# A change to a kernel

A Trainium2 kernel in raw Bass. Each change is traced through the code before it is run; then its result is given, and at the end why.

## The inputs

From the reference program:

~~~python
D_MODEL = 1024
BATCH = 1
SEQ = 512
DEPTH = 1
DEC_BATCH = 8
DEC_SEQ = 1
PAST_LEN = 256
PAGE_SIZE = 128
SSD_EXPAND = 2
D_INNER = SSD_EXPAND * D_MODEL
SSD_HEAD_DIM = 64
SSD_HEADS = D_INNER // SSD_HEAD_DIM
SSD_GROUPS = 4
SSD_HPG = SSD_HEADS // SSD_GROUPS
SSD_STATE = 128
SSD_CONV = 4
SSD_CONV_DIM = D_INNER + 2 * SSD_GROUPS * SSD_STATE
SSD_CHUNK = 128
NSA_HEADS = 16
NSA_KV_HEADS = 4
NSA_GQ = NSA_HEADS // NSA_KV_HEADS
NSA_HEAD_DIM = 64
CMP_LEN = 32
CMP_STRIDE = 16
CMP_RATIO = CMP_LEN // CMP_STRIDE
CMP_HIDDEN = 2 * NSA_HEAD_DIM
SEL_BLOCK = 64
SEL_TOPN = 16
SEL_FORCE = 1.0e4
WINDOW = 512
QUERY_BLOCK = 128
MEM_TOKENS = 256
MEM_HEADS = 4
MEM_HEAD_DIM = 256
D_FF = 2816
FFN_CONV = 3
ROPE_THETA = 10000.0
EPS = 1e-6
N_BRANCH = 3
IN_SIZES = (D_INNER, SSD_CONV_DIM, SSD_HEADS, NSA_HEADS * NSA_HEAD_DIM,
            6 * NSA_KV_HEADS * NSA_HEAD_DIM, 3 * NSA_HEADS, MEM_HEADS * MEM_HEAD_DIM,
            N_BRANCH * D_MODEL)
D_IN_PROJ = sum(IN_SIZES)
~~~

The reference program's inputs, by name, type and shape:

~~~text
x_prompt: float32 [1, 512, 1024]
x_sample: float32 [8, 1, 1024]
cache_nsa_cmp_k: float32 [1, 20, 128, 4, 64]
cache_nsa_cmp_v: float32 [1, 20, 128, 4, 64]
cache_nsa_sel_k: float32 [1, 20, 128, 4, 64]
cache_nsa_sel_v: float32 [1, 20, 128, 4, 64]
state_nsa_win_k: float32 [1, 8, 256, 4, 64]
state_nsa_win_v: float32 [1, 8, 256, 4, 64]
state_ssd_conv: float32 [1, 8, 3, 3072]
state_ssd: float32 [1, 8, 32, 64, 128]
cache_mem_k: float32 [1, 8, 256, 4, 256]
cache_mem_v: float32 [1, 8, 256, 4, 256]
state_ffn_conv: float32 [1, 8, 2, 5632]
page_table: int32 [8, 2]
mem_prompt: float32 [1, 256, 1024]
norm_mix: float32 [1, 1024]
w_in: float32 [1, 1024, 11856]
b_merge: float32 [1, 3, 1024]
ssd_conv_w: float32 [1, 4, 3072]
ssd_conv_b: float32 [1, 3072]
ssd_dt_bias: float32 [1, 32]
ssd_a_log: float32 [1, 32]
ssd_d: float32 [1, 32]
ssd_norm: float32 [1, 2048]
w_ssd_o: float32 [1, 2048, 1024]
nsa_q_norm: float32 [1, 64]
nsa_k_norm: float32 [1, 3, 64]
cmp_k_pe: float32 [1, 32, 64]
cmp_k_w1: float32 [1, 2048, 128]
cmp_k_w2: float32 [1, 128, 64]
cmp_v_pe: float32 [1, 32, 64]
cmp_v_w1: float32 [1, 2048, 128]
cmp_v_w2: float32 [1, 128, 64]
w_nsa_o: float32 [1, 1024, 1024]
mem_norm: float32 [1, 1024]
w_mem_kv: float32 [1, 1024, 2048]
mem_q_norm: float32 [1, 256]
mem_k_norm: float32 [1, 256]
w_mem_o: float32 [1, 1024, 1024]
w_out: float32 [1, 1024, 1024]
norm_ffn: float32 [1, 1024]
w_up: float32 [1, 1024, 5632]
ffn_conv_w: float32 [1, 3, 5632]
ffn_conv_b: float32 [1, 5632]
w_down: float32 [1, 2816, 1024]
~~~

## The kernel

This version passes the check below. Parts that the changes do not touch are left out, as marked.

~~~python
from contextlib import ExitStack
import numpy as np
import concourse.bass as bass
from concourse import mybir
F32 = mybir.dt.float32
F32R = mybir.dt.float32r
I32 = mybir.dt.int32
ACT = mybir.ActivationFunctionType
ALU = mybir.AluOpType
AX_X = mybir.AxisListType.X
P = 128
D_MODEL = 1024
SEQ = 512
DEC = 8
COLS = SEQ + DEC
PAST = 256
PAGE = 128
PAGES = PAST // PAGE
KC = D_MODEL // P
TT = SEQ // P
D_INNER = 2048
DI = D_INNER // P
SSD_HEADS = 32
# ... lines 24 to 29 left out
HEADS = 16
KV = 4
GQ = HEADS // KV
HD = 64
CMP_LEN = 32
CMP_STRIDE = 16
NCP = SEQ // CMP_STRIDE - 1
NCS = PAST // CMP_STRIDE - 1
# ... lines 38 to 45 left out
ROWS = DEC * HEADS
DIAG = P + HEADS
PROMPT = slice(0, SEQ)
SAMPLE = slice(SEQ, COLS)
class Order:
    def __init__(self, eng, sem):
        self.eng, self.sem, self.base, self.n = eng, sem, 0, 0
# ... lines 53 to 55 left out
    def settle(self):
        self.eng.wait_ge(self.sem, self.base + self.n)
    def enter(self, i, per, first=0):
# ... lines 59 to 63 left out
class Stage:
    taken = []
    def __init__(self, nc, ctx):
        self.nc, self.ctx = nc, ctx
    def sb(self, name, shape, dt=F32):
        return self.ctx.enter_context(self.nc.sbuf_tensor(name, shape, dt))
    def ps(self, name, shape):
        return self.ctx.enter_context(self.nc.psum_tensor(name, shape, F32))
    def sem(self, name):
        sem = self.nc.alloc_semaphore(name)
        Stage.taken.append(sem)
        return sem
    @staticmethod
    def retire_semaphores(nc):
        nc.clear_and_free_semaphores(Stage.taken)
        Stage.taken.clear()
        nc.all_engine_barrier()
# ... lines 81 to 89 left out
    def __init__(self, s, name, w_dram, raw=None, rings_of=None):
        self.w, self.kin, self.tiles = w_dram, w_dram.shape[2], w_dram.shape[0]
# ... lines 92 to 98 left out
        self.landed = [s.sem(f"{name}_landed{u}") for u in range(2)]
        self.high, self.low, self.used = s.sem(name + "_high"), s.sem(name + "_low"), s.sem(name + "_used")
        self.begun = False
    def begin(self, block, rings_from=None):
        @block.sync
        def _(sp):
            if rings_from is not None:
                sp.wait_ge(rings_from.low, rings_from.total)
            for b in range(2):
                self.load_piece(sp, 0, b)
        @block.gpsimd
        def _(pool):
            for b in range(2):
                self.write_low_of(pool, 0, b)
# ... lines 113 to 118 left out
    def load_piece(self, sp, i, b):
        t, j = b // self.per, b % self.per
        n = self.chunks(j)
        src = self.w[bass.ds(i * 2 + t, 1), :, j * KC:j * KC + n].rearrange("a p k m -> (a p) k m")
        sp.dma_start(self.raw[:, b % 2, 0:n], src).then_inc(self.landed[b % 2], 16)
    def chunks(self, j):
        return min(KC, self.kin - j * KC)
    def load(self, sp):
        for b in range(2 if self.begun else 0, 2 * self.per):
            if b >= 2:
                sp.wait_ge(self.low, b - 1)
            self.load_piece(sp, 0, b)
        with sp.Fori(1, self.tiles // 2) as i:
            for b in range(2 * self.per):
                sp.wait_ge(self.low, i * (2 * self.per) + (b - 1))
                self.load_piece(sp, i, b)
# ... lines 135 to 159 left out
    def multiply(self, pe, i, b, out, x, chunk, parts, start=True, stop=True):
# ... lines 161 to 189 left out
        block = ctx.enter_context(nc.Block())
        names = [n for n in c if n in d]
        @block.sync
        def _(sp):
            for n in range(2):
                half = slice(n * KC // 2, (n + 1) * KC // 2)
                sp.dma_start(x[:, half, :], d["x"][:, half, :]).then_inc(loaded, 16)
            for n in names:
                sp.dma_start(c[n][:], d[n]).then_inc(loaded, 16)
            sp.wait_ge(loaded, 16 * (2 + len(names)))
# ... lines 200 to 206 left out
        squared, summed, scaled = s.sem(name + "_squared"), s.sem(name + "_summed"), s.sem(name + "_scaled")
        act_order, normed, high, low = (s.sem(name + x) for x in ("_act", "_normed_k", "_high", "_low"))
        landed = s.sem(name + "_landed")
        block = ctx.enter_context(nc.Block())
# ... lines 211 to 213 left out
            def _(sp):
                for n in range(4):
                    sp.dma_start(src[:, n * QUARTER:(n + 1) * QUARTER, :],
                                 src_dram[:, n * QUARTER:(n + 1) * QUARTER, :]).then_inc(landed, 16)
# ... lines 218 to 238 left out
        def _(pe):
            for k in range(chunks):
                pe.wait_ge(squared, k + 1)
                for n, part in enumerate(parts):
                    w = part.stop - part.start
                    mm = pe.matmul(total[:, n, 0:w], ones[:, :], sq[:, k % 2, part], start=k == 0,
                                   stop=k == chunks - 1)
                mm.then_inc(summed, 1)
# ... lines 247 to 276 left out
        dve_order, stored, silu_done = s.sem("ssd_dve"), s.sem("ssd_stored"), s.sem("ssd_silu_done")
        block = ctx.enter_context(nc.Block())
        @block.sync
        def _(sp):
            steps.load(sp)
            sp.dma_start(conv_s[:], d["ssd_state_conv"]).then_inc(state_landed, 16)
            w.load(sp)
            sp.wait_ge(silu_done, XBC)
            sp.dma_start(d["out_p_conv"], tails[:]).then_inc(stored, 16)
            sp.dma_start(d["out_s_conv"], conv_s[:]).then_inc(stored, 16)
            sp.wait_ge(stored, 32)
        @block.gpsimd
        def _(pool):
            w.write_low(pool)
# ... lines 291 to 379 left out
        self.both = s.sb("dt_both", [H, 2, DEC])
# ... lines 381 to 388 left out
        self.dve_order, self.act_order, self.pe_order, self.ready, self.exped, self.expand_landed = (
            s.sem("dt_" + n) for n in ("dve", "act", "pe", "ready", "exped", "expand_landed"))
        self.expand = scratch
    def load(self, sp):
        sp.dma_start(self.expand, self.d["expand"]).then_inc(self.expand_landed, 16)
    def dve_all(self, dve):
        H = SSD_HEADS
        c, dt_raw, dxs, both, dtar, dts, dta = self.c, self.dt_raw, self.dxs, self.both, self.dtar, self.dts, self.dta
# ... lines 397 to 399 left out
        act_order, pe_order, ready, exped = self.act_order, self.pe_order, self.ready, self.exped
# ... lines 401 to 455 left out
        for n, src in enumerate((self.dts, self.dta)):
# ... lines 457 to 462 left out
        rows = self.dtar[:, :, 0, :]
# ... lines 464 to 475 left out
def scan(nc, d, c, xbct, zt, dxs, dtr, ec, wend, cdec, negcum, cumt, scratch):
    W = HPG * HEAD_P
    XC = W // P
    HC = DI // 2
# ... lines 480 to 515 left out
        turned, gained, gated, dve_order, made_r = (s.sem("sc_" + x) for x in (
            "turned", "gained", "gated", "dve", "made_r"))
        diag_ready, on_rows, outer, stepped, read_out = (s.sem("sc_" + x) for x in (
            "diag_ready", "on_rows", "outer", "stepped", "read_out"))
        landed, stored = [s.sem(f"sc_landed{u}") for u in range(TT)], [s.sem(f"sc_stored{u}") for u in range(TT)]
        sample_x, prompt_stored = s.sem("sc_sample_x"), s.sem("sc_prompt_stored")
        block = ctx.enter_context(nc.Block())
# ... lines 523 to 531 left out
            def copy(g, k):
                pos = slice(k * P, (k + 1) * P)
                pool.tensor_copy(bc[:, k % 2, 0, :], at(xbct, g + DI)[:, pos])
                pool.tensor_copy(bc[:, k % 2, 1, :], at(xbct, g + (DI + GROUPS))[:, pos])
                pool.tensor_copy(xs[:, k % 2], xbct[:, bass.ds(g * XC, XC), pos]).then_inc(copied, 1)
# ... lines 537 to 544 left out
                    ins = pool.tensor_tensor(diag[:, k % 2, n], c["ident"][:].unsqueeze(1).broadcast_to([P, G2, P]),
                                             xbct[:, first:first + G2, col].broadcast_to([P, G2, P]), ALU.mult)
# ... lines 547 to 769 left out
def gain_and_square(nc, c, zt, split, r, following):
    with ExitStack() as ctx:
# ... lines 772 to 774 left out
        squared, summed, act_order, gained, high, low = (s.sem("gn_" + x) for x in (
            "squared", "summed", "act", "gained", "high", "low"))
        block = ctx.enter_context(nc.Block())
# ... lines 778 to 796 left out
        def _(pe):
            for k in range(DI):
                pe.wait_ge(squared, k + 1)
                for m, part in enumerate(HALF_PARTS):
                    mm = pe.matmul(total[:, m, 0:HALF], c["ones"][:], sq[:, k % 2, part], start=k == 0,
                                   stop=k == DI - 1)
                mm.then_inc(summed, 1)
        @block.vector
        def _(dve):
            def split_chunk(k):
                dve.wait_ge(high, k + 1)
                dve.tensor_tensor(split[:, 1, k, :], zt[:, k, :], split[:, 0, k, :].bitcast(F32),
                                  ALU.subtract).then_inc(low, 1)
# ... lines 810 to 818 left out
def merge_branch(nc, d, c, name, n, w, src, kin, h, mixed, r, following=None):
    with ExitStack() as ctx:
# ... lines 821 to 824 left out
        pg = s.ps(name + "_pg", [P, 2, 2, 512])
        po = s.ps(name + "_po", [P, 2, 2, 512])
        gated, evacuated, dve_order, high, low = (s.sem(name + x) for x in (
            "_gated", "_evacuated", "_dve", "_src_high", "_src_low"))
        block = ctx.enter_context(nc.Block())
        @block.sync
        def _(sp):
            w.load(sp)
        @block.gpsimd
        def _(pool):
            w.write_low(pool)
        @block.tensor
        def _(pe):
            with pe.Fori(0, KC // 2) as i:
                for u in range(2):
# ... lines 840 to 842 left out
                    if whole:
                        pe.wait_ge(low, kin)
# ... lines 845 to 848 left out
        def _(act):
            act.preload_act_table(ACT.Sigmoid)
            bias = c["b_merge"][:, n * KC:(n + 1) * KC]
# ... lines 852 to 854 left out
            def turn(i, last):
                for u in range(2):
# ... lines 857 to 860 left out
                    act.activation(halves(gate[:, u, :]), pg[:, u, :, 0:HALF], ACT.Sigmoid,
                                   bias=bias[:, bass.ds(t, 1)]).then_inc(gated, 1)
# ... lines 863 to 884 left out
        if following is not None:
            following.begin(block)
NQ = HEADS // 2
NR = NQ + KV
CK, CV, SV = NR, NR + 2, NR + 4
# ... lines 890 to 896 stand in the diff
        sq = s.sb("nq_sq", [P, COLS])
        r = s.sb("nq_r", [P, COLS])
        n = s.sb("nq_n", [P, 2, COLS])
        t2 = s.sb("nq_t2", [P, COLS])
# ... lines 901 to 903 left out
        evacuated, stored, squared, summed, logged, scaled, normed, turned = (s.sem("nq_" + x) for x in (
# ... lines 905 to 907 left out
        block = ctx.enter_context(nc.Block())
        def turns(eng, turn):
            turn(0, (1,), (), False)
            with eng.Fori(1, NR // 2) as i:
                turn(i, (0, 1), (0, 1), False)
            turn(NR // 2, (0,), (0, 1), False)
            with eng.Fori(NR // 2 + 1, w.tiles // 2 - 1) as i:
                turn(i, (), (), False)
# ... lines 916 to 922 stand in the diff
            sp.dma_start(d["out_cmp"], qk[:, CK:CK + 4, :]).then_inc(stored, 16)
            sp.dma_start(d["out_v"], vt[:]).then_inc(stored, 16)
            sp.wait_ge(stored, 48)
        @block.gpsimd
        def _(pool):
            w.write_low(pool)
        @block.tensor
        def _(pe):
            def turn(i, norm, rotate, last):
                for u in range(2):
# ... lines 933 to 935 left out
                    if u in norm:
# ... lines 937 to 939 left out
                        mm.then_inc(summed, 1)
                    if u in rotate:
# ... lines 942 to 944 left out
                        mm.then_inc(turned, 1)
            turns(pe, turn)
        @block.scalar
        def _(act):
            act.preload_act_table_set("natural_log_exp_and_others")
            w.write_first(act)
            for name, table in tables.items():
                act.dma_start(table[:], d[name]).then_inc(tables_landed, 16)
            def turn(i, norm, rotate, last):
                for u in range(2):
                    t = i * 2 + u
                    if u in norm:
                        act.wait_ge(evacuated, t + 2)
                        act.activation(sq[:], at(qk, t - 1), ACT.Square).then_inc(squared, 1)
                    w.write_ahead(act, i, u, last)
                    if u in norm:
                        act.wait_ge(summed, t)
                        if rotate:
                            act.wait_ge(normed, t - 1)
                        act.activation(halves(r[:]), pss[:, :, 0:HALF], ACT.Ln, scale=1.0 / HD,
                                       bias=c["eps"][:, 0:1]).then_inc(logged, 1)
                        act.wait_ge(logged, t)
                        act.activation(r[:], r[:], ACT.Exp, scale=-0.5).then_inc(scaled, 1)
            turns(act, turn)
        @block.vector
        def _(dve):
            dve.memset(t2[:], 0.0).then_inc(evacuated, 2)
            dve.wait_ge(tables_landed, 16 * len(tables))
# ... lines 973 to 979 left out
            def rotate_tile(t, u):
                dve.wait_ge(normed, t + 1)
                dve.tensor_tensor(at(qk, t), n[:, u, :], c["cos"][:], ALU.mult).then_inc(times_cos, 1)
                dve.wait_ge(turned, t + 1)
                dve.tensor_tensor(halves(t2[:]), prt[:, :, 0:HALF], halves(c["sin"][:]), ALU.mult).then_inc(times_sin, 1)
                dve.wait_ge(times_sin, t + 1)
                dve.tensor_tensor(at(qk, t), at(qk, t), t2[:], ALU.add).then_inc(rotated, 1)
# ... lines 987 to 995 left out
            with dve.Fori(1, NR // 2) as i:
                turn(i, (0, 1), (0, 1), False)
            turn(NR // 2, (0,), (0, 1), False)
            for dst, first, stop in ((qk, NR // 2 + 1, SV // 2), (vt, SV // 2, w.tiles // 2)):
# ... lines 1000 to 1197 stand in the diff
    GROUPS_T = [[2, 3], [1], [0]]
    EV = 1 + 2 * len(GROUPS_T)
    PARTS = 1 + TT
    with ExitStack() as ctx:
        s = Stage(nc, ctx)
        qs = s.sb("ap_qs", [P, 2, SEQ])
# ... lines 1204 to 1214 left out
        copied, scored, shifted, exped = (s.sem("ap_" + x) for x in ("copied", "scored", "shifted", "exped"))
        scaled, scaled_w, turned, evacuated = (s.sem("ap_" + x) for x in ("scaled", "scaled_w", "turned", "evac"))
        summed, written, dve_order, pool_ready, windows = (s.sem("ap_" + x) for x in (
            "summed", "written", "dve", "pool_ready", "windows"))
        table = s.sb("ap_table", [1, DEC * PAGES], I32)
        table_landed, pages_landed = s.sem("ap_table_landed"), s.sem("ap_pages_landed")
        block = ctx.enter_context(nc.Block())
# ... lines 1222 to 1229 left out
        def _(sp):
            sp.dma_start(table[:], d["page_table"]).then_inc(table_landed, 16)
            sp.wait_ge(table_landed, 16)
            for q in range(DEC):
                for g in range(PAGES):
                    page = sp.value_load(table[0:1, q * PAGES + g:q * PAGES + g + 1], min_val=0,
                                         max_val=d["pool_sel_k"].shape[0] - 1)
                    sp.dma_start(kt_sel[:, :, q, g * PAGE:(g + 1) * PAGE],
                                 d["pool_sel_k"][bass.ds(page, 1)].rearrange("a p k n -> (a p) k n")
                                 ).then_inc(pages_landed, 16)
# ... lines 1240 to 1242 left out
            sp.wait_ge(pages_landed, 16 * DEC * PAGES)
        @block.gpsimd
        def _(pool):
            def copy(g, ch):
                pool.tensor_copy(qs[:, ch, :], at(qk, g + ch * GQ)[:, PROMPT]).then_inc(copied, 1)
            def scale(g, u):
# ... lines 1249 to 1267 left out
        def _(pe):
            ident = c["ident"]
            def score(g, u, part, first=False):
                v = g * UNITS + u
                ch, half = u // 2, slice((u % 2) * HD, (u % 2 + 1) * HD)
                if part == 0:
                    if u % 2 == 0:
                        pe.wait_ge(copied, g * 2 + (ch + 1))
                    if not first:
                        pe.wait_ge(shifted, v * 5 - 4)
# ... lines 1278 to 1438 left out
        vt = s.sb("as_vt", [P, DEC, PAGES, KV * HD])
# ... lines 1440 to 1447 left out
        table = s.sb("as_table", [1, DEC * PAGES], I32)
# ... lines 1449 to 1456 left out
        table_landed, k_landed = s.sem("as_table_landed"), s.sem("as_k_landed")
        v_landed, vw_landed = s.sem("as_v_landed"), s.sem("as_vw_landed")
        pe_order, act_order, dve_order, pool_order = (s.sem("as_" + x) for x in ("pe", "act", "dve", "pool"))
        dve_steps, shift_ready = s.sem("as_dve_steps"), s.sem("as_shift_ready")
        PE_SEL_VALUES = 6
        block = ctx.enter_context(nc.Block())
# ... lines 1463 to 1476 left out
        def _(pool):
            pool.memset(qd[:], 0.0).then_inc(pool_order, 1)
            pool.memset(pd[:], 0.0).then_inc(pool_order, 1)
# ... lines 1480 to 1600 left out
MD = D_MODEL // MEM_HEADS
HALVES = MD // P
# ... lines 1603 to 1610 left out
        evacuated, stored = s.sem("mp_evacuated"), s.sem("mp_stored")
        block = ctx.enter_context(nc.Block())
        @block.sync
        def _(sp):
            w.load(sp)
            sp.wait_ge(evacuated, 2 + 2 * MC)
            sp.dma_start(d["out_mem_v"], mkv[:, MC:2 * MC, :]).then_inc(stored, 16)
            sp.wait_ge(stored, 16)
        @block.tensor
        def _(pe):
            for first, stop, x, parts in ((0, MC, mem, (slice(0, MEM),)), (MC, turns, h, HALF_PARTS)):
                with pe.Fori(first, stop) as i:
                    for u in range(2):
                        pe.wait_ge(evacuated, i * 2 + (u + 1))
                        w.multiply(pe, i, u, lambda n: pp[:, u, n, 0:parts[n].stop - parts[n].start], x, 0, parts)
        @block.scalar
        def _(act):
            w.write_first(act)
            def turn(i, last):
                for u in range(2):
                    w.write_ahead(act, i, u, last)
            tile_loop(act, 0, turns, turn)
# ... lines 1633 to 1655 left out
        pv = s.ps("mn_pv", [P, 2, 512])
        squared, summed, logged, scaled, normed = (s.sem("mn_" + x) for x in (
            "squared", "summed", "logged", "scaled", "normed"))
        stored, rows_done, rows_out = s.sem("mn_stored"), s.sem("mn_rows"), s.sem("mn_rows_out")
        block = ctx.enter_context(nc.Block())
# ... lines 1661 to 1712 left out
        def _(sp):
            sp.wait_ge(normed, MEM_HEADS)
            sp.dma_start(d["out_mem_k"], mk).then_inc(stored, 16)
            sp.wait_ge(stored, 16)
# ... lines 1717 to 1726 left out
        scored, shifted, exped, weighted, turned, evacuated, summed, written, dve_order = (s.sem("am_" + x) for x in (
            "scored", "shifted", "exped", "weighted", "turned", "evacuated", "summed", "written", "dve"))
        block = ctx.enter_context(nc.Block())
# ... lines 1730 to 1814 left out
        landed = [s.sem(f"sm_landed{u}") for u in range(slots)]
        used, pe_order, act_order, dve_order, zeroed = (s.sem("sm_" + x) for x in ("used", "pe", "act", "dve", "zeroed"))
        dve_steps, shift_ready = s.sem("sm_dve_steps"), s.sem("sm_shift_ready")
        block = ctx.enter_context(nc.Block())
        @block.gpsimd
        def _(pool):
            pool.memset(qd[:], 0.0).then_inc(zeroed, 1)
            pool.memset(wd[:], 0.0).then_inc(zeroed, 1)
        @block.sync
        def _(sp):
            for u in range(slots):
                sp.dma_start(ring[:, u], d["mem_kv"][u]).then_inc(landed[u], 16)
            with sp.Fori(0, 2 * DEC // slots - 1) as i:
                for u in range(slots):
                    sp.wait_ge(used, i * slots + (u + 1))
                    sp.dma_start(ring[:, u], d["mem_kv"][bass.ds(i * slots + (u + slots), 1)].rearrange(
                        "a p k n -> (a p) k n")).then_inc(landed[u], 16)
# ... lines 1832 to 1906 left out
        evacuated, stored, high, low, loaded = (s.sem(name + v) for v in (
            "_evacuated", "_stored", "_src_high", "_src_low", "_loaded"))
        block = ctx.enter_context(nc.Block())
        @block.sync
        def _(sp):
            if whole:
                sp.wait_ge(low, kin)
                sp.dma_start(dst[:], again).then_inc(loaded, 16)
            w.load(sp)
            if out is not None:
                sp.wait_ge(evacuated, 2 + KC)
                sp.dma_start(out, dst[:]).then_inc(stored, 16)
                sp.wait_ge(stored, 16)
        @block.gpsimd
        def _(pool):
            w.write_low(pool)
# ... lines 1923 to 1933 left out
        def _(act):
            w.write_first(act)
            if whole:
                high_of(act, src, x, kin, high)
            def turn(i, last):
                for u in range(2):
                    w.write_ahead(act, i, u, last)
            tile_loop(act, 0, KC // 2, turn)
# ... lines 1942 to 1954 left out
def expand_ffn(nc, d, c, h, act_t, w, following):
    with ExitStack() as ctx:
# ... lines 1957 to 1964 left out
        evacuated, convolved, silued, dve_order, state_landed, stored, made, high, low = (s.sem("up_" + x) for x in (
            "evacuated", "convolved", "silued", "dve", "state_landed", "stored", "made", "out_high", "out_low"))
        PER_HALF = 1 + 1 + (FCONV - 1) + 1 + 1 + 1
        TILE = 2 * PER_HALF - 1
        block = ctx.enter_context(nc.Block())
        @block.sync
        def _(sp):
            sp.dma_start(conv_s[:], d["ffn_state"]).then_inc(state_landed, 16)
            w.load(sp)
        @block.gpsimd
        def _(pool):
            w.write_low(pool)
        @block.tensor
        def _(pe):
            with pe.Fori(0, FC // 2) as i:
                for u in range(2):
                    pe.wait_ge(evacuated, i * 2 + (u + 1))
                    for m in range(2):
                        w.multiply(pe, i, 2 * u + m, lambda n: pp[:, u, m, n, 0:HALF], h, 0, HALF_PARTS)
# ... lines 1984 to 1988 left out
            def join(t, u):
                act.wait_ge(convolved, t + 3)
                act.activation(sil[:, u, :], acc[:, u, 0, :], ACT.Silu).then_inc(silued, 1)
                act.wait_ge(made, t + 1)
                act.copy(act_t[:, 0, bass.ds(t, 1), :].rearrange("p a n -> p (a n)"), sil[:, u, :]).then_inc(high, 1)
# ... lines 1994 to 2062 left out
        def _(sp):
            sp.wait_ge(low, FC)
            sp.dma_start(d["out_p_ffn"], tails[:]).then_inc(stored, 16)
            sp.dma_start(d["out_s_ffn"], conv_s[:]).then_inc(stored, 16)
            sp.wait_ge(stored, 32)
# ... lines 2068 to 2075 left out
NSA_CONSTANTS = {
# ... lines 2077 to 2087 left out
def build_layer(nc, d):
    both = (PROMPT, SAMPLE)
    Stage.taken.clear()
    with ExitStack() as whole:
# ... lines 2092 to 2094 left out
        mixed, gates_raw = top.sb("mixed", [P, KC, COLS]), top.sb("gates_raw", [3 * HEADS, COLS])
# ... lines 2096 to 2121 left out
        with ExitStack() as ctx:
            s = Stage(nc, ctx)
            ot = s.sb("ot", [P, KC, COLS])
            with ExitStack() as inner:
                s = Stage(nc, inner)
                nsa = {n: s.sb("c_" + n, shape) for n, shape in NSA_CONSTANTS.items()}
                qk = s.sb("qk", [P, SV, COLS])
                vr = s.sb("vr", [P, TT + 1, 2 * KV * HD])
                gates, gates_s = s.sb("gates", [P, TT, 3 * HEADS]), s.sb("gates_s", [ROWS, 3])
                kct, vcp, vcs = s.sb("kct", [P, CMP_P + CMP_S]), s.sb("vcp", [P, KV, HD]), s.sb("vcs", [P, KV, HD])
# ... lines 2132 to 2139 stand in the diff
            Stage.retire_semaphores(nc)
            w = SplitWeights(Stage(nc, ctx), "mn", d["w_nsa_merge"])
            merge_branch(nc, d, c, "mn", 1, w, ot, KC, h, mixed, None)
        with ExitStack() as late:
            w_out = SplitWeights(Stage(nc, late), "po", d["w_out"])
# ... lines 2145 to 2172 left out
def tiles(w):
# ... lines 2174 to 2177 left out
def constants():
    f = np.float32
    i = np.arange(P)
    pos = np.concatenate([np.arange(SEQ), np.full(DEC, PAST)]).astype(f)
# ... lines 2182 to 2185 left out
    rotate = np.zeros((P, P), f)
# ... lines 2187 to 2195 left out
    return {
        "ident": np.eye(P, dtype=f), "ident2": np.tile(np.eye(SSD_HEADS, dtype=f), (2, 1)), "ones": np.ones((P, P), f),
# ... lines 2198 to 2208 left out
        "eps": np.full((P, 1), EPS, f),
    }
def by_pair(pool):
    lead = pool.shape[:-3]
    n = len(lead)
# ... lines 2214 to 2219 stand in the diff
    cut = np.cumsum([D_INNER, XBC * P, SSD_HEADS, HEADS * HD, 6 * KV * HD, 3 * HEADS, D_MODEL])
    wz, wxbc, wdt, wq, wkv, wg, wqm, wm = np.split(f["w_in"], cut, axis=1)
    order = [2 * GQ * ch + GQ * par + g for ch in range(2) for g in range(GQ) for par in range(2)]
    wq = wq.reshape(D_MODEL, HEADS, HD)[:, order].reshape(D_MODEL, HEADS * HD)
    w_nsa_o = f["w_nsa_o"].reshape(HEADS, HD, D_MODEL)[order].reshape(HEADS * HD, D_MODEL)
    ck, cv, sk, sv, wk, wv = np.split(wkv, 6, axis=1)
    first = np.zeros((D_MODEL, 2 * P), np.float32)
# ... lines 2227 to 2239 left out
    a = {
# ... lines 2241 to 2244 left out
        "w_qk": tiles(np.concatenate([wq, sk, wk, ck, cv, sv, wv], axis=1)),
        "w_nsa_merge": np.concatenate([tiles(merge[1]), tiles(w_nsa_o)], axis=2),
        "w_mkv_qm": tiles(np.concatenate([f["w_mem_kv"], wqm], axis=1)),
        "w_mem_merge": np.concatenate([tiles(merge[2]), tiles(f["w_mem_o"])], axis=2),
        "w_out": tiles(f["w_out"]),
# ... lines 2250 to 2256 stand in the diff
        "win_v": win_v.reshape(DEC, PAGES, P, KV * HD).transpose(2, 0, 1, 3),
        "win_k_rows": win_k.reshape(DEC, -1), "win_v_rows": win_v.reshape(DEC, -1),
        "cmp_w1": np.stack([f[n].reshape(CMP_LEN // 2, P, P).transpose(1, 0, 2) for n in ("cmp_k_w1", "cmp_v_w1")], 1),
        "cmp_w2": np.stack([np.tile(f[n], (1, 2)) for n in ("cmp_k_w2", "cmp_v_w2")], 1),
        "cmp_pe": np.stack([p.reshape(CMP_LEN // 2, P).T for p in pe], 1),
# ... lines 2262 to 2304 left out
    for n, shape in OUTPUTS.items():
        d[n] = nc.dram_tensor(n, shape, F32, kind="ExternalOutput").ap()
    d["gates_turn"] = nc.dram_tensor("gates_turn", [DEC, 3 * HEADS], F32, kind="Internal").ap()
# ... lines 2308 to 2316 left out
~~~

## The check

Each version is built for the chip and then run in the instruction-level simulator with its race detector on. The run must end, and the outputs must be finite and agree with the reference within bounds. A version can fail by a data race, a semaphore race, a deadlock, NaN or inf, wrong values, a read of memory that it has not written, or a refusal by the build. The simulator fills memory that was never written with NaN and refuses most reads of bytes that still belong to an earlier tile.

## Change 1, to the kernel above

~~~diff
--- before.py
+++ after.py
@@ -890,7 +890,24 @@
 CMP_P = KV * NCP
 CMP_S = KV * DEC * NCS
 QK_SCALE = HD ** -0.5
-def project_nsa(nc, d, c, h, qk, vt, tables):
+class CompressedPages:
+    def __init__(self, s, d):
+        self.d = d
+        self.rows = s.sb("cp_rows", [P, 2, DEC * PAGES, KV, CMP_STRIDE // 2, PAGE // CMP_STRIDE])
+        self.table = s.sb("cp_table", [1, DEC * PAGES], I32)
+        self.table_landed = s.sem("cp_table_landed")
+        self.landed = [s.sem("cp_landed_" + x) for x in "kv"]
+    def load_table(self, sp):
+        sp.dma_start(self.table[:], self.d["page_table"]).then_inc(self.table_landed, 16)
+    def load(self, sp, n):
+        if n == 0:
+            sp.wait_ge(self.table_landed, 16)
+        pools = [self.d["pool_cmp_" + x] for x in "kv"]
+        page = sp.value_load(self.table[0:1, n:n + 1], min_val=0, max_val=pools[0].shape[0] - 1)
+        for kind, pool in enumerate(pools):
+            sp.dma_start(self.rows[:, kind, n], pool[bass.ds(page, 1)].rearrange("a p k l n -> (a p) k l n")
+                         ).then_inc(self.landed[kind], 16)
+def project_nsa(nc, d, c, h, qk, vt, tables, pages):
     with ExitStack() as ctx:
         s = Stage(nc, ctx)
         w = SplitWeights(s, "nq", d["w_qk"])
@@ -916,7 +933,14 @@
             turn(w.tiles // 2 - 1, (), (), True)
         @block.sync
         def _(sp):
-            w.load(sp)
+            pages.load_table(sp)
+            for b in range(2):
+                w.load_piece(sp, 0, b)
+            for t in range(2, w.tiles):
+                sp.wait_ge(w.low, t - 1)
+                w.load_piece(sp, t // 2, t % 2)
+                if t - 2 < DEC * PAGES:
+                    pages.load(sp, t - 2)
             sp.wait_ge(rotated, NR)
             sp.dma_start(d["out_k"], qk[:, NQ:NR, :]).then_inc(stored, 16)
             sp.wait_ge(evacuated, 2 + w.tiles)
@@ -1000,198 +1024,186 @@
                 with dve.Fori(first, stop) as i:
                     for u in range(2):
                         evacuate(i, u, dst, (i - (first if dst is vt else 0)) * 2 + u)
-def turn_rows(d, c, s, block, vt, gates_raw, vr, gates, gates_s):
+def compress_rows(nc, d, c, qk, kct, vcp, vcs, vt, gates_raw, vr, gates, gates_s, pages, scratch):
+    LANES = CMP_STRIDE // 2
+    STEP = KV * (SEQ // CMP_STRIDE) + 2
+    ROW = LANES * STEP + SEQ // CMP_STRIDE
+    CHUNKS = PAST // CMP_STRIDE
     G = 3 * HEADS
-    gs = s.sb("tr_gs", [DEC, G])
-    pv = s.ps("tr_pv", [P, 2, 512])
-    pg = s.ps("tr_pg", [P, TT + 1, G])
-    rows_done, rows_out, gates_done, gates_out, stored = (s.sem("tr_" + x) for x in (
-        "rows_done", "rows_out", "gates_done", "gates_out", "stored"))
-    parts = [(slice(i * P, (i + 1) * P), P) for i in range(TT)] + [(SAMPLE, DEC)]
-    @block.tensor
-    def _(pe):
-        for i, (part, m) in enumerate(parts):
-            mm = pe.transpose(pg[0:m, i, :], gates_raw[:, part], c["ident"][0:G, 0:G])
-        mm.then_inc(gates_done, 1)
-        for i, (part, m) in enumerate(parts):
-            if i >= 2:
-                pe.wait_ge(rows_out, i)
-            for k in range(4):
-                mm = pe.transpose(pv[0:m, i % 2, k * P:(k + 1) * P], vt[:, k, part], c["ident"][:])
-            mm.then_inc(rows_done, 1)
-    @block.scalar
-    def _(act):
-        act.preload_act_table(ACT.Sigmoid)
-        act.wait_ge(gates_done, 1)
-        act.activation(gs[:], pg[0:DEC, TT, :], ACT.Sigmoid).then_inc(gates_out, 1)
-        act.activation(gates[:], pg[:, 0:TT, :], ACT.Sigmoid)
-        act.wait_ge(gates_out, 1)
-        act.dma_start(d["gates_turn"], gs[:]).then_inc(stored, 16)
-        act.wait_ge(stored, 16)
-        act.dma_start(gates_s[:], d["gates_turn"].rearrange("s (h b) -> (s h) b", b=3)).then_inc(stored, 16)
-    @block.vector
-    def _(dve):
-        dve.memset(vr[:, TT, :], 0.0).then_inc(rows_out, 1)
-        dve.wait_ge(rows_out, 1)
-        for i, (part, m) in enumerate(parts):
-            dve.wait_ge(rows_done, i + 1)
-            dve.tensor_copy(vr[0:m, i, :], pv[0:m, i % 2, :]).then_inc(rows_out, 1)
-    return stored
-def compress_rows(nc, d, c, qk, kct, vcp, vcs, vt, gates_raw, vr, gates, gates_s):
-    PAIRS = CMP_LEN // 2
+    PW = CMP_P + NCP
     NP_ALL = CMP_P + CMP_S
     with ExitStack() as ctx:
         s = Stage(nc, ctx)
-        tp = s.sb("cm_tp", [P, KV, SEQ])
-        ts = s.sb("cm_ts", [P, 2, KV, DEC // 2, PAST])
-        w1 = s.sb("cm_w1", [P, 2, PAIRS, P])
+        flat = scratch[:].rearrange("p a b -> p (a b)")[:, 0:2 * ROW].rearrange("p (k n) -> p k n", k=2)
+        w1 = s.sb("cm_w1", [P, 2, 2 * LANES, P])
         w2 = s.sb("cm_w2", [P, 2, 2 * HD])
-        pos = s.sb("cm_pos", [P, 2, PAIRS])
+        pos = s.sb("cm_pos", [P, 2, 2 * LANES])
         pb = s.sb("cm_pb", [P, 2])
-        hid = s.sb("cm_hid", [P, NP_ALL])
+        hid = [s.sb("cm_hid" + x, [P, NP_ALL]) for x in "kv"]
         r = s.sb("cm_r", [P, NP_ALL])
         n = s.sb("cm_n", [P, NP_ALL])
         t2 = s.sb("cm_t2", [P, NP_ALL])
-        table = s.sb("cm_table", [1, DEC * PAGES], I32)
-        php = s.ps("cm_php", [P, 512])
-        phs = s.ps("cm_phs", [P, 512])
-        ppe = php[:, 510:512]
+        gs = s.sb("tr_gs", [DEC, G])
+        firsts = [x[:, 0:KV * DEC * CHUNKS].rearrange("p (k s n) -> p k s n", k=KV, s=DEC) for x in (n, t2)]
+        php = s.ps("cm_php", [P, 2, 256])
+        pha = s.ps("cm_pha", [P, 2, 512])
+        phb = s.ps("cm_phb", [P, 2, 512])
         pa = s.ps("cm_pa", [P, 2, 512])
         pv = s.ps("cm_pv", [P, 2, KV, HD])
-        w_landed, table_landed, half_used = s.sem("cm_w_landed"), s.sem("cm_table"), s.sem("cm_half_used")
-        pages_landed = [s.sem(f"cm_pages{u}") for u in range(2)]
+        pg = pv[:].rearrange("p a k n -> p (a k n)")[:, 0:(TT + 1) * G].rearrange("p (i g) -> p i g", g=G)
+        w_landed, w2_landed, laid = [s.sem(f"cm_w_landed{u}") for u in range(2)], s.sem("cm_w2_landed"), s.sem("cm_laid")
+        turned = [s.sem(f"cm_turned{u}") for u in range(2)]
+        summed, moved, joined, hidden = (s.sem("cm_" + x) for x in ("summed", "moved", "joined", "hidden"))
         products, act_order, dve_order = s.sem("cm_products"), s.sem("cm_act"), s.sem("cm_dve")
-        turned = [s.sem(f"cm_turned{u}") for u in range(2)]
-        shifted = s.sem("cm_shifted")
+        rows_done, rows_out, gates_done, gates_out, gates_laid = (s.sem("tr_" + x) for x in (
+            "rows_done", "rows_out", "gates_done", "gates_out", "stored"))
         block = ctx.enter_context(nc.Block())
         parts = ((0, CMP_P), (CMP_P, NP_ALL))
+        rows = [(slice(i * P, (i + 1) * P), P) for i in range(TT)] + [(SAMPLE, DEC)]
+        def lanes(kind):
+            return flat[:, kind, 0:LANES * STEP].rearrange("p (l x) -> p l x", l=LANES)
+        def lay_rows(eng, kind, par):
+            for kv in range(KV):
+                src = qk[(kv % 2) * HD:(kv % 2 + 1) * HD, CK + 2 * kind + kv // 2, PROMPT].rearrange(
+                    "p (n l two) -> p l n two", l=LANES, two=2)[:, :, :, par]
+                ins = eng.tensor_copy(lanes(kind)[par * HD:(par + 1) * HD, :, kv * 32:(kv + 1) * 32], src)
+            ins.then_inc(turned[par], 1)
         @block.sync
         def _(sp):
-            sp.dma_start(table[:], d["page_table"]).then_inc(table_landed, 16)
-            sp.dma_start(w1[:], d["cmp_w1"]).then_inc(w_landed, 16)
-            sp.dma_start(w2[:], d["cmp_w2"]).then_inc(w_landed, 16)
-            sp.dma_start(pos[:], d["cmp_pe"]).then_inc(w_landed, 16)
-            sp.wait_ge(table_landed, 16)
-            for kind, name in enumerate(("pool_cmp_k", "pool_cmp_v")):
-                for q in range(DEC):
-                    part, qq = q // (DEC // 2), q % (DEC // 2)
-                    if kind and qq == 0:
-                        sp.wait_ge(half_used, part + 1)
-                    for g in range(PAGES):
-                        page = sp.value_load(table[0:1, q * PAGES + g:q * PAGES + g + 1], min_val=0,
-                                             max_val=d[name].shape[0] - 1)
-                        src = d[name][bass.ds(page, 1)].rearrange("a p k n -> (a p) k n")
-                        lo = g * PAGE
-                        sp.dma_start(ts[0:HD, part, :, qq, lo:lo + PAGE], src).then_inc(pages_landed[part], 16)
-                        skip = 1 if g == 0 else 0
-                        sp.dma_start(ts[HD:P, part, :, qq, lo - 1 + skip:lo - 1 + PAGE],
-                                     src[:, :, skip:PAGE]).then_inc(pages_landed[part], 16)
-        def turn_rows_under(eng, kind, half):
-            for kv in range(KV):
-                rows = slice((kv % 2) * HD, (kv % 2 + 1) * HD)
-                last = eng.tensor_copy(tp[half * HD:(half + 1) * HD, kv, 0:SEQ - half],
-                                       qk[rows, CK + 2 * kind + kv // 2, half:SEQ])
-            last.then_inc(turned[half], 1)
-        gates_laid = turn_rows(d, c, s, block, vt, gates_raw, vr, gates, gates_s)
+            sp.dma_start(pos[:], d["cmp_pe"]).then_inc(laid, 16)
+            for kind in range(2):
+                sp.dma_start(w1[:, kind], d["cmp_w1"][:, kind]).then_inc(w_landed[kind], 16)
+            sp.dma_start(w2[:], d["cmp_w2"]).then_inc(w2_landed, 16)
+            sp.wait_ge(gates_laid, 32)
         @block.gpsimd
         def _(pool):
+            pool.memset(flat[:, :, LANES * STEP:], 0.0).then_inc(turned[0], 1)
             for kind in range(2):
-                if kind:
-                    pool.wait_ge(half_used, 1)
-                turn_rows_under(pool, kind, 0)
+                lay_rows(pool, kind, 0)
         @block.tensor
         def _(pe):
-            pe.wait_ge(w_landed, 48)
+            for i, (part, m) in enumerate(rows):
+                mm = pe.transpose(pg[0:m, i, :], gates_raw[:, part], c["ident"][0:G, 0:G])
+            mm.then_inc(gates_done, 1)
+            for i, (part, m) in enumerate(rows):
+                if i >= 2:
+                    pe.wait_ge(rows_out, i)
+                for k in range(4):
+                    mm = pe.transpose(pa[0:m, i % 2, k * P:(k + 1) * P], vt[:, k, part], c["ident"][:])
+                mm.then_inc(rows_done, 1)
             for kind in range(2):
-                pe.wait_ge(turned[0], kind + 1)
-                pe.wait_ge(turned[1], kind + 1)
-                for l in range(PAIRS):
-                    pe.matmul(php[:, 0:CMP_P], w1[:, kind, l, :],
-                              tp[:, :, 2 * l:2 * l + CMP_STRIDE * (NCP - 1) + 1:CMP_STRIDE],
-                              start=l == 0, stop=l == PAIRS - 1)
-                for part in range(2):
-                    pe.wait_ge(pages_landed[part], 16 * DEC * PAGES * (kind + 1))
-                    out = phs[:, 0:CMP_S].rearrange("p (k s) -> p k s", k=KV)[
-                        :, :, part * (DEC // 2) * NCS:(part + 1) * (DEC // 2) * NCS]
-                    for l in range(PAIRS):
-                        mm = pe.matmul(out, w1[:, kind, l, :],
-                                       ts[:, part, :, :, 2 * l:2 * l + CMP_STRIDE * (NCS - 1) + 1:CMP_STRIDE].rearrange(
-                                           "p k s n -> p (k s) n"),
-                                       start=l == 0, stop=l == PAIRS - 1)
-                    mm.then_inc(half_used, 1)
-                for l in range(PAIRS):
-                    mm = pe.matmul(ppe[:, kind:kind + 1], w1[:, kind, l, :], pos[:, kind, l:l + 1], start=l == 0,
-                                   stop=l == PAIRS - 1)
-                mm.then_inc(products, 1)
-                pe.wait_ge(act_order, 3 * (kind + 1) if kind == 0 else 3 + 3 + 3)
-                if kind == 0:
-                    for m, (a, b) in enumerate(parts):
-                        mm = pe.matmul(pa[:, m, 0:b - a], w2[:, 0, :], hid[:, a:b], start=True, stop=True)
-                    mm.then_inc(products, 1)
-                    pe.wait_ge(act_order, 4)
-                    pe.wait_ge(dve_order, 1)
-                    for m, (a, b) in enumerate(parts):
-                        mm = pe.matmul(pa[:, m, 0:b - a], c["head_ones"][:], r[:, a:b], start=True, stop=True)
-                    mm.then_inc(products, 1)
-                    pe.wait_ge(dve_order, 2)
-                    for m, (a, b) in enumerate(parts):
-                        mm = pe.matmul(pa[:, m, 0:b - a], c["rotate"][:], n[:, a:b], start=True, stop=True)
-                    mm.then_inc(products, 1)
-                else:
-                    for kv in range(KV):
-                        pe.matmul(pv[0:NCP, 0, kv, :], hid[:, kv * NCP:(kv + 1) * NCP], w2[:, 1, 0:HD], start=True,
-                                  stop=True)
-                    for kv in range(KV):
-                        a = CMP_P + kv * DEC * NCS
-                        mm = pe.matmul(pv[0:DEC * NCS, 1, kv, :], hid[:, a:a + DEC * NCS], w2[:, 1, 0:HD],
-                                       start=True, stop=True)
-                    mm.then_inc(products, 1)
+                pe.wait_ge(w_landed[kind], 16)
+                pe.wait_ge(turned[0], kind + 2)
+                pe.wait_ge(turned[1], kind + 2)
+                for l in range(LANES):
+                    for half in range(2):
+                        x = flat[:, kind, l * STEP + half:l * STEP + half + (KV + 1) * 32].rearrange(
+                            "p (a n) -> p a n", a=KV + 1)[:, :, 0:NCP]
+                        pe.matmul(php[:, kind, 0:PW], w1[:, kind, half * LANES + l, :], x, start=l + half == 0,
+                                  stop=l + half == LANES)
+                pe.wait_ge(pages.landed[kind], 16 * DEC * PAGES)
+                for half, out in enumerate((pha, phb)):
+                    for l in range(LANES):
+                        mm = pe.matmul(out[:, kind, :], w1[:, kind, half * LANES + l, :], pages.rows[:, kind, :, :, l, :],
+                                       start=l == 0, stop=l == LANES - 1)
+                    mm.then_inc(summed, 1)
+            pe.wait_ge(w2_landed, 16)
+            pe.wait_ge(hidden, 2)
+            pe.wait_ge(rows_out, 1 + len(rows))
+            for m, (a, b) in enumerate(parts):
+                mm = pe.matmul(pa[:, m, 0:b - a], w2[:, 0, :], hid[0][:, a:b], start=True, stop=True)
+            mm.then_inc(products, 1)
+            pe.wait_ge(hidden, 4)
+            pe.wait_ge(gates_out, 2)
+            for kv in range(KV):
+                pe.matmul(pv[0:NCP, 0, kv, :], hid[1][:, kv * NCP:(kv + 1) * NCP], w2[:, 1, 0:HD], start=True, stop=True)
+            for kv in range(KV):
+                a = CMP_P + kv * DEC * NCS
+                mm = pe.matmul(pv[0:DEC * NCS, 1, kv, :], hid[1][:, a:a + DEC * NCS], w2[:, 1, 0:HD], start=True,
+                               stop=True)
+            mm.then_inc(products, 1)
+            pe.wait_ge(act_order, 1)
+            pe.wait_ge(dve_order, 1)
+            for m, (a, b) in enumerate(parts):
+                mm = pe.matmul(pa[:, m, 0:b - a], c["head_ones"][:], r[:, a:b], start=True, stop=True)
+            mm.then_inc(products, 1)
+            pe.wait_ge(dve_order, 2)
+            for m, (a, b) in enumerate(parts):
+                mm = pe.matmul(pa[:, m, 0:b - a], c["rotate"][:], n[:, a:b], start=True, stop=True)
+            mm.then_inc(products, 1)
         @block.scalar
         def _(act):
-            o = Order(act, act_order)
+            act.preload_act_table(ACT.Sigmoid)
+            act.wait_ge(gates_done, 1)
+            act.activation(gs[:], pg[0:DEC, TT, :], ACT.Sigmoid).then_inc(gates_out, 1)
+            act.activation(gates[:], pg[:, 0:TT, :], ACT.Sigmoid).then_inc(gates_out, 1)
+            act.wait_ge(gates_out, 1)
+            act.dma_start(d["gates_turn"], gs[:]).then_inc(gates_laid, 16)
+            act.wait_ge(gates_laid, 16)
+            act.dma_start(gates_s[:], d["gates_turn"].rearrange("s (h b) -> (s h) b", b=3)).then_inc(gates_laid, 16)
             act.preload_act_table(ACT.Silu)
             for kind in range(2):
-                act.wait_ge(products, 1 if kind == 0 else 5)
-                o(act.activation(pb[:, kind:kind + 1], ppe[:, kind:kind + 1], ACT.Copy))
-                o.settle()
-                o(act.activation(hid[:, 0:CMP_P], php[:, 0:CMP_P], ACT.Silu, bias=pb[:, kind:kind + 1]))
-                o(act.activation(hid[:, CMP_P:], phs[:, 0:CMP_S], ACT.Silu, bias=pb[:, kind:kind + 1]))
-                if kind == 0:
-                    act.wait_ge(products, 2)
-                    act.activation(r[:, 0:CMP_P], pa[:, 0, 0:CMP_P], ACT.Square)
-                    o(act.activation(r[:, CMP_P:], pa[:, 1, 0:CMP_S], ACT.Square))
-                    act.wait_ge(products, 3)
-                    act.activation(r[:, 0:CMP_P], pa[:, 0, 0:CMP_P], ACT.Ln, scale=1.0 / HD, bias=c["eps"][:, 0:1])
-                    o(act.activation(r[:, CMP_P:], pa[:, 1, 0:CMP_S], ACT.Ln, scale=1.0 / HD, bias=c["eps"][:, 0:1]))
-                    o.settle()
-                    o(act.activation(r[:], r[:], ACT.Exp, scale=-0.5))
+                act.wait_ge(summed, 2 * kind + 1)
+                out = firsts[kind].rearrange("p k s (g n) -> p (s g) k n", g=PAGES)
+                act.activation(pb[:, kind:kind + 1], php[:, kind, CMP_P:CMP_P + 1], ACT.Copy)
+                act.copy(out, pha[:, kind, :].rearrange("p (x k n) -> p x k n", x=DEC * PAGES, k=KV)).then_inc(moved, 1)
+                act.wait_ge(moved, kind + 1)
+                act.activation(hid[kind][:, 0:CMP_P], php[:, kind, 0:CMP_P], ACT.Silu,
+                               bias=pb[:, kind:kind + 1]).then_inc(hidden, 1)
+                act.wait_ge(joined, kind + 1)
+                act.activation(hid[kind][:, CMP_P:].rearrange("p (k s n) -> p k s n", k=KV, s=DEC),
+                               firsts[kind][:, :, :, 0:NCS], ACT.Silu, bias=pb[:, kind:kind + 1]).then_inc(hidden, 1)
+            act.wait_ge(products, 1)
+            act.activation(r[:, 0:CMP_P], pa[:, 0, 0:CMP_P], ACT.Square)
+            act.activation(r[:, CMP_P:], pa[:, 1, 0:CMP_S], ACT.Square).then_inc(act_order, 1)
+            act.wait_ge(products, 3)
+            act.activation(r[:, 0:CMP_P], pa[:, 0, 0:CMP_P], ACT.Ln, scale=1.0 / HD, bias=c["eps"][:, 0:1])
+            act.activation(r[:, CMP_P:], pa[:, 1, 0:CMP_S], ACT.Ln, scale=1.0 / HD,
+                           bias=c["eps"][:, 0:1]).then_inc(act_order, 1)
+            act.wait_ge(act_order, 2)
+            act.activation(r[:], r[:], ACT.Exp, scale=-0.5).then_inc(act_order, 1)
         @block.vector
         def _(dve):
-            o = Order(dve, dve_order)
             gain = c["cmp_gain"][:, 0:1]
-            turn_rows_under(dve, 0, 1)
-            dve.wait_ge(half_used, 1)
-            turn_rows_under(dve, 1, 1)
+            dve.memset(vr[:, TT, :], 0.0).then_inc(rows_out, 1)
+            lay_rows(dve, 0, 1)
+            dve.wait_ge(laid, 16)
+            for kind in range(2):
+                ins = dve.tensor_copy(lanes(kind)[:, :, KV * 32:KV * 32 + 2],
+                                      pos[:, kind, :].rearrange("p (a l) -> p l a", a=2))
+            ins.then_inc(turned[1], 1)
+            dve.wait_ge(rows_out, 1)
+            for i, (part, m) in enumerate(rows):
+                dve.wait_ge(rows_done, i + 1)
+                dve.tensor_copy(vr[0:m, i, :], pa[0:m, i % 2, :]).then_inc(rows_out, 1)
+            lay_rows(dve, 1, 1)
+            def join(kind):
+                dve.wait_ge(moved, kind + 1)
+                dve.wait_ge(summed, 2 * kind + 2)
+                second = phb[:, kind, :].rearrange("p (s g k n) -> p s g k n", s=DEC, g=PAGES, k=KV)
+                first = firsts[kind].rearrange("p k s n -> p s k n")
+                half = CHUNKS // PAGES
+                dve.tensor_tensor(first[:, :, :, 0:half - 1], first[:, :, :, 0:half - 1], second[:, :, 0, :, 1:half], ALU.add)
+                dve.tensor_tensor(first[:, :, :, half - 1:CHUNKS - 1], first[:, :, :, half - 1:CHUNKS - 1],
+                                  second[:, :, 1], ALU.add).then_inc(joined, 1)
+            join(0)
+            join(1)
+            dve.wait_ge(products, 1)
+            dve.tensor_copy(n[:, 0:CMP_P], pa[:, 0, 0:CMP_P])
+            dve.tensor_copy(n[:, CMP_P:], pa[:, 1, 0:CMP_S]).then_inc(dve_order, 1)
             dve.wait_ge(products, 2)
-            dve.wait_ge(act_order, 4)
-            dve.tensor_copy(n[:, 0:CMP_P], pa[:, 0, 0:CMP_P])
-            o(dve.tensor_copy(n[:, CMP_P:], pa[:, 1, 0:CMP_S]))
-            dve.wait_ge(act_order, 6)
-            dve.wait_ge(dve_order, 1)
-            o(dve.scalar_tensor_tensor(out=n[:], in0=n[:], scalar=gain, in1=r[:], op0=ALU.mult, op1=ALU.mult))
-            o.settle()
-            dve.wait_ge(products, 4)
-            o(dve.tensor_tensor(t2[:, 0:CMP_P], pa[:, 0, 0:CMP_P], c["cmp_sin"][:, 0:CMP_P], ALU.mult))
-            o(dve.tensor_tensor(t2[:, CMP_P:], pa[:, 1, 0:CMP_S], c["cmp_sin"][:, CMP_P:], ALU.mult))
-            o(dve.tensor_tensor(n[:], n[:], c["cmp_cos"][:], ALU.mult))
-            o.settle()
-            dve.tensor_tensor(kct[:], n[:], t2[:], ALU.add)
-            dve.wait_ge(products, 6)
             dve.tensor_copy(vcp[0:NCP], pv[0:NCP, 0])
             dve.tensor_copy(vcs[0:DEC * NCS], pv[0:DEC * NCS, 1])
-        @block.sync
-        def _(sp):
-            sp.wait_ge(gates_laid, 32)
+            dve.wait_ge(act_order, 3)
+            dve.wait_ge(dve_order, 1)
+            dve.scalar_tensor_tensor(out=n[:], in0=n[:], scalar=gain, in1=r[:], op0=ALU.mult,
+                                     op1=ALU.mult).then_inc(dve_order, 1)
+            dve.wait_ge(products, 4)
+            dve.tensor_tensor(t2[:, 0:CMP_P], pa[:, 0, 0:CMP_P], c["cmp_sin"][:, 0:CMP_P], ALU.mult)
+            dve.tensor_tensor(t2[:, CMP_P:], pa[:, 1, 0:CMP_S], c["cmp_sin"][:, CMP_P:], ALU.mult)
+            dve.tensor_tensor(n[:], n[:], c["cmp_cos"][:], ALU.mult).then_inc(dve_order, 1)
+            dve.wait_ge(dve_order, 3)
+            dve.tensor_tensor(kct[:], n[:], t2[:], ALU.add)
 def attend_prompt(nc, d, c, qk, vr, gates, kct, vcp, ot, kt_sel):
     UNITS = KV
     BLOCKS = [(kb, i) for kb in range(TT) for i in range(kb, TT)]
@@ -2132,8 +2144,9 @@
                 c.update(nsa)
                 with ExitStack() as rows:
                     vt = Stage(nc, rows).sb("vt", [P, 4, COLS])
-                    project_nsa(nc, d, c, h, qk, vt, nsa)
-                    compress_rows(nc, d, c, qk, kct, vcp, vcs, vt, gates_raw, vr, gates, gates_s)
+                    pages = CompressedPages(Stage(nc, rows), d)
+                    project_nsa(nc, d, c, h, qk, vt, nsa, pages)
+                    compress_rows(nc, d, c, qk, kct, vcp, vcs, vt, gates_raw, vr, gates, gates_s, pages, ot)
                 kt_sel = Stage(nc, inner).sb("kt_sel", [P, 2, DEC, PAST + 1])
                 attend_prompt(nc, d, c, qk, vr, gates, kct, vcp, ot, kt_sel)
                 attend_sample_nsa(nc, d, c, qk, vr, gates_s, kct, vcs, ot, kt_sel)
@@ -2214,6 +2227,9 @@
     a = pool.reshape(lead + (pool.shape[-3], KV // 2, 2, HD))
     a = a.transpose(tuple(range(n)) + (n + 2, n + 3, n + 1, n))
     return a.reshape(lead + (P, KV // 2, pool.shape[-3]))
+def by_lane(pool):
+    a = pool.reshape(-1, PAGE // CMP_STRIDE, CMP_STRIDE // 2, 2, KV, HD).transpose(0, 3, 5, 4, 2, 1)
+    return a.reshape(-1, P, KV, CMP_STRIDE // 2, PAGE // CMP_STRIDE)
 def lay_out(v):
     f = {n: np.asarray(a)[0] if np.asarray(a).ndim and n not in (
         "x_prompt", "x_sample", "page_table", "mem_prompt") else np.asarray(a) for n, a in v.items()}
@@ -2250,7 +2266,7 @@
         "w_up": np.concatenate([tiles(f["w_up"][:, :D_FF]), tiles(f["w_up"][:, D_FF:])], axis=2),
         "w_down": tiles(f["w_down"]),
         "ssd_state": state, "ssd_state_conv": conv, "ffn_state": ffn.reshape(P, FC, 2, DEC * FCONV),
-        "pool_cmp_k": f["cache_nsa_cmp_k"].transpose(0, 3, 2, 1), "pool_cmp_v": f["cache_nsa_cmp_v"].transpose(0, 3, 2, 1),
+        "pool_cmp_k": by_lane(f["cache_nsa_cmp_k"]), "pool_cmp_v": by_lane(f["cache_nsa_cmp_v"]),
         "pool_sel_k": by_pair(f["cache_nsa_sel_k"]),
         "pool_sel_v": f["cache_nsa_sel_v"].reshape(-1, PAGE, KV * HD),
         "win_k": by_pair(win_k).transpose(1, 2, 0, 3),
~~~

### Trace

1. The hunks in order.
 - `CompressedPages` adds `cp_rows` [P,2,16,4,8,8] (32768 bytes per partition), `cp_table`, and the semaphores `cp_table_landed`, `cp_landed_k` and `cp_landed_v`.
 - The `project_nsa` sync queue unrolls the weight load and interleaves the page DMAs.
 - `turn_rows` goes, and `compress_rows` absorbs it. It lays the prompt out in `scratch` (`ot`) and uses PSUM `php`, `pha`, `phb`, `pa`, `pv` with `pg` inside `pv`. It adds semaphores `summed`, `moved`, `joined` and `hidden`.
 - `build_layer` makes `pages` and passes `ot`. The host gains `by_lane` for both compressed pools.

2. Weight loading. `w_qk` has 1024+6·256 = 2560 columns, so 20 tiles, and `kin` 8 gives one piece per tile.
 - The old loop waits for `low >= i*2 + (b-1)`. At i=1, b=0 that is 1; the new t=2 also waits for 1 and loads piece (1,0). At t=10 it waits for 9 and loads (5,0). At t=19 it waits for 18 and loads (9,1), as before.
 - `t - 2` runs 0..17, and the guard admits 0..15, which is all 16 pages. `load(sp, 0)` waits for the table first.
 - Several page DMAs share one semaphore, and an intermediate value would say nothing. The only wait is `16 * DEC * PAGES` = 256, the full total of that kind, so it closes.

3. Is the page layout right? `by_lane` splits a page as (chunk 8, lane 8, two, kv, hd) and transposes to (two, hd, kv, lane, chunk). Partition is then two·64+hd. `cmp_w1` reshaped to (16,128,128) has the same row meaning, with pair index `half*8 + l`. The DMA source [P,4,8,8] matches `rows[:, kind, n]`.

4. Prompt layout. `STEP` = 130 and `ROW` = 8·130+32 = 1072, so two rows take 2144 of the 4160 elements in `ot`.
 - Lane l holds chunk n of head kv at `kv*32+n`, and the two position columns at 128 and 129.
 - For l=0, half=0 the operand reads heads at 0..30 and a fifth group at 128..158. For l=7, half=1 the slice is 911..1071, inside 1072.
 - The fifth group reads position column 128 or 129 first, then other data. Who writes those bytes? They are the next lane, or the tail set by `pool.memset(flat[:, :, LANES * STEP:], 0.0)`.
 - PE waits for `turned[0] >= kind+2` (memset 1, rows 2, 3) and `turned[1] >= kind+2` (rows 1, positions 2, rows 3). All bytes are written. The junk columns 125..154 are never read.
 - Half 0 takes chunk n, half 1 takes n+1, and column 124 sums weights with positions for both halves. `stop` fires only at l=7, half=1. The bias `php[:, kind, CMP_P:CMP_P+1]` is right.

5. Sample join. `pha` and `phb` hold [page 16, kv 4, chunk 8] = 512 columns, one bank per kind. `act.copy` writes `firsts` with (s g) at stride 8, which merges because s steps 16 and g steps 8.
 - Join adds second-half chunks 1..7 of page 0 to 0..6, and chunks 0..7 of page 1 to 7..14. That gives 15 windows.
 - `firsts` needs 512 of 604 columns of `n` and `t2`.
 - The in-place adds touch disjoint columns, after `moved` and `summed >= 2` (then 4).

6. Reuse of `n` and `t2`. Can DVE overwrite `n` before ACT has read it? PE waits `hidden >= 2` before product 1, and DVE waits for product 1. For `t2`, PE waits `hidden >= 4` before product 2, and DVE writes `t2` after product 4. Both close.

7. The tail chain. Products are 1 key, 2 value, 3 norm sum, 4 rotation.
 - PE writes the norm sum after `act_order` 1 and `dve_order` 1, so both readers of `pa` are done. Rotation follows `dve_order` 2, which follows `act_order` 3, after the Ln reads.
 - DVE's multiply by `cmp_cos` waits for product 4, so the PE read of `n` is over. The final add waits for `dve_order >= 3`.
 - `pb` is written one instruction before the ACT copy that carries `moved`. The ACT queue is strict FIFO, and `act.wait_ge(moved, kind + 1)` precedes its use as bias.

8. Rows and gates. `rows_out` counts memset 1, then copies 2..6. At i=2 PE waits for 2, so copy 0 has left bank 0 of `pa`; at i=4 it waits for 4, copy 2. The key product waits for 6. `pg` takes 240 columns of `pv`'s bank, and the value product waits for `gates_out` 2. `gates_laid` rises to 16, then to 32 after a wait. No cycle appears: DVE reaches the row copies after only the position DMA.

9. PSUM space: `php` 1, `pha` 2, `phb` 2, `pa` 2, `pv` 1 = 8 banks, exactly full. SBUF: `compress_rows` drops `tp` (8192) and `ts` (32768) and the pages take 32768, but these now live through `project_nsa` as well. That total needs the left-out constants and weight rings, so it cannot be formed.

10. Does `php` share a bank across engines? It is [P,2,256], so both kinds lie in 2 KiB. ACT reads kind 0 after `summed >= 1`. PE goes on through 8 `phb` matmuls and then writes `php[:, 1]`, waiting only on `w_landed`, `turned` and no ACT semaphore.
 - The bytes differ, and kind 0's group is finished, so the clear of its written-bits loses nothing. By bytes there is no race.
 - By bank the accesses are formally unordered. The Trainium skill's PSUM page says that different engines in one bank and quadrant at one time collide, at any columns. Eight 512-column matmuls lie between, against three short ACT instructions, so overlap in time is unlikely though not excluded.

11. A second bank question. The old `dve.wait_ge(act_order, 4)` before the copies out of `pa` is gone. After product 1, ACT's Square and DVE's copy both read `pa[:, 0]`. Two reads are no data race, and values are unchanged in a byte model. The same PSUM page counts read against read as a collision on silicon. Whether the simulator reports it is not settled by the printed lines.

12. Operands. GpSimd touches only SBUF. The moving operand `pages.rows[:, kind, :, :, l, :]` has steps 256, 64, 1 with counts 16, 4, 8; the first two merge, and even unmerged the pattern fits four dimensions. The join operands have three free dimensions. Each `second` view reads PSUM as one input only, which is legal for VectorE.

13. Weighing. Data, counts and indices close everywhere. The open risks are the bank sharing of steps 10 and 11, which would be a B if enforced at bank level, and the unformed SBUF total. The riskiest new access is the fifth-group read of `flat`, closed by `pe.wait_ge(turned[0], kind + 2)` and its twin. The forecast is a pass, with the bank questions as the main doubt.

Verdict before the run: it passes the check (chance of passing: 60 in 100).

### Result

The version failed with a data race.

~~~text
PsumBankConflict: PSUM bank conflict (core 0): Activation READ(cm_php) and the earlier PE WRITE(cm_php) both use PSUM bank 0, partitions 0-31, and nothing orders them: the earlier instruction is PE instruction #4805 and engine Activation is only synchronized with PE instructions through #4795.
Prior Instruction I-5625 :  PE Matmult out=[dt.float32@cm_php_set+256:[[512, 128], [1, 155]]] in=[dt.float32@ot_set+1073:[[4160, 128], [32, 5], [1, 31]], dt.float32@cm_w1_set+3072:[[4096, 128], [1, 128]]] start_tensor_calc=False stop_tensor_calc=False tile_size=(128, 128) tile_position=(0, 0) 
Current Instruction I-5691 : ACT Activation wait:S[cm_summed]>=1 out=[dt.float32@cm_pb_set:[[2, 128], [1, 1]]] in=[dt.float32@cm_php_set+124:[[512, 128], [1, 1]], 0, 1, 0] func=ActivationFunctionType.Copy 
~~~

## Trying a fix

Step 10 found it. PE #4805, writing `cm_php_set+256`, is the kind 1, `l=0`, `half=1` matmul; Activation's bias read at column 124 is synchronized only through #4795. PE needs `hidden >= 1` first. Step 11 names the same slip on `pa`: DVE must wait for `act_order` 1.

~~~diff
--- before.py
+++ after.py
@@ -1094,4 +1094,6 @@
             for kind in range(2):
                 pe.wait_ge(w_landed[kind], 16)
+                if kind:
+                    pe.wait_ge(hidden, 1)
                 pe.wait_ge(turned[0], kind + 2)
                 pe.wait_ge(turned[1], kind + 2)
@@ -1190,4 +1192,5 @@
             join(1)
             dve.wait_ge(products, 1)
+            dve.wait_ge(act_order, 1)
             dve.tensor_copy(n[:, 0:CMP_P], pa[:, 0, 0:CMP_P])
             dve.tensor_copy(n[:, CMP_P:], pa[:, 1, 0:CMP_S]).then_inc(dve_order, 1)
~~~

`hidden` 1 comes from the activation that reads `php` last for kind 0, and it needs only `summed` 1, which PE gives before the new wait. `act_order` 1 needs only product 1, so neither wait closes a cycle, and both Squares precede the DVE copies. The later `pa` and `pv` uses are chained through PE. No count or space total changes. The remaining doubt is a second fault beyond the point where this run stopped. Chance of passing: 86 in 100.

The patched version passed the check.

The run confirms that both waits together pass; it was not made on a chip. No run tested either wait alone, and the message names only the `php` pair. The patch cures the fault and gives up some overlaps, among them kind 1's `php` matmuls with ACT's kind 0 reads, and the Squares with DVE's `pa` copies. The forecast's "needs only `summed` 1" omits `gates_done`, `gates_out`, `gates_laid` and `moved`, none of which needs the new PE wait; "needs only product 1" omits `joined` 1 and 2, raised before DVE's new wait.

## Why change 1 failed

The deciding rule is in the message and on the Trainium skill's PSUM page: different engines must be ordered per bank and quadrant, whatever the columns. On a chip the PSUM page gives an error and wrong reads if the accesses overlap; nothing printed excludes that, for instance when ACT is late after its wait for the first gate DMA and its table load.

The old kernel reused `php` too, protected by `pe.wait_ge(act_order, 3 * (kind + 1) if kind == 0 else 3 + 3 + 3)`.

The trace in hindsight. Step 10 set the pair aside as "unlikely though not excluded". Overlap was judged by matmul count, with ACT assumed prompt. The printed ACT queue holds `act.wait_ge(gates_laid, 16)` and a Silu preload before that read, and a race detector looks for an ordering, not a duration. The PSUM page that the step cited asks for a guard by bank and quadrant, so step 13 should have forecast a failure.

Step 11 excused its pair as two reads with "values are unchanged in a byte model", although the same page counts two reads as a collision. The patched version orders that pair too; whether the checker would have reported it was not run.

The numbers in steps 4 and 9, 1072 per row and 8 banks, recount correctly.

To carry over. When a change double-buffers a PSUM tile or drops a cross-engine wait, compute the bank of each half and demand a semaphore path between every two accesses by different engines to one bank and quadrant, reads included. Disjoint columns or a long run of matmuls between is not an order.
